# A change to a kernel

A Trainium2 kernel in raw Bass. Each change is traced through the code before it is run; then its result is given, and at the end why.

## The inputs

From the reference program:

~~~python
D_MODEL = 1024
BATCH = 1
SEQ = 256
DEPTH = 1
RET_HEADS = 4
RET_HEAD_DIM = D_MODEL // 2 // RET_HEADS
RET_WIDTH = RET_HEADS * RET_HEAD_DIM
RET_CHUNK = 128
DN_HEADS = 4
DN_HEAD_DIM = D_MODEL // 2 // DN_HEADS
DN_WIDTH = DN_HEADS * DN_HEAD_DIM
DN_CHUNK = 64
CONV_WIDTH = 4
ROPE_THETA = 10000.0
N_GROUPS = 4
EXPERTS_PER_GROUP = 8
N_EXPERTS = N_GROUPS * EXPERTS_PER_GROUP
TOP_K = 2
D_EXPERT = D_MODEL // 2
N_MOD = 6
NORM_EPS = 1e-6
IN_COLS = 4 * RET_WIDTH + 4 * DN_WIDTH + 2 * DN_HEADS
N_MIXERS = 4
EPS = 1e-6
POOL_WINDOWS = (2, 4, 8, 16)
POOL_GROUP = D_MODEL // len(POOL_WINDOWS)
S5_GROUP = 16
S5_GROUPS = D_MODEL // S5_GROUP
S5_STATE = 64
S5_DT_MIN = 1e-3
S5_DT_MAX = 1e-1
LRU_WIDTH = D_MODEL
LRU_BLOCKS = 4
LRU_BLOCK = LRU_WIDTH // LRU_BLOCKS
LRU_CONV = 4
LRU_C = 8.0
SB_HEADS = 16
SB_HEAD_DIM = D_MODEL // SB_HEADS
SB_Q_BLOCK = 128
FFN_HIDDEN = 2816
FFN_CONV = 3
_drawn_inputs = setup_inputs
def setup_inputs(seed=0):
    out = dict(first_inputs(seed))
    for name, value in second_inputs(seed + 1).items():
        if name != "x":
            out[name + "_2"] = value
    return out
def setup_inputs(seed=0):
    import zlib
    import numpy as np
    out = dict(_drawn_inputs(seed))
    spreads = {}
    factors = {'norm1_w': 3.449,
     'dn_norm_w': 4.595,
     'norm2_w': 3.37,
     'b_group': 23.52,
     'b_expert': 4.678,
     'final_norm_w': 102.77,
     'norm_mix_g_2': 74.585,
     'norm_ffn_g_2': 17.694,
     'pool_b_2': 123.33,
     'ffn_conv_b_2': 34.54}
    for name, (base, spread) in spreads.items():
        noise = np.random.default_rng([zlib.crc32(name.encode()), seed]).standard_normal(out[name].shape)
        drawn = base * np.exp(spread * noise) if base else spread * noise
        out[name] = __import__('jax').numpy.asarray(drawn.astype(out[name].dtype))
    for name, factor in factors.items():
        out[name] = (out[name] * factor).astype(out[name].dtype)
    return out
~~~

## The kernel

This version passes the check below. Parts that the changes do not touch are left out, as marked.

~~~python
from contextlib import ExitStack
import numpy as np
import concourse.bass as bass
from concourse import mybir
ALU = mybir.AluOpType
ACT = mybir.ActivationFunctionType
AX = mybir.AxisListType.X
F32 = mybir.dt.float32
F32R = mybir.dt.float32r
I32 = mybir.dt.int32
U32 = mybir.dt.uint32
R = 4
SLOTS = 64
NBLK = 256 // SLOTS
NE = 32
SPARE = 9999.0
MIDDLE = NE // 2
SMALL_LOADS = 12 * 16
WINDOWS = (2, 4, 8, 16)
class Tally:
    def __init__(self, sem):
        self.sem, self.n, self.at = sem, 0, {}
    def up(self, *name):
        self.n += 1
        if name:
            self.at[name] = self.n
        return self.sem, 1
    def now(self):
        return self.sem, self.n
    def of(self, *name):
        return self.sem, self.at[name]
class Banks:
    def __init__(self):
        self.turn, self.count, self.kept, self.at = 0, [0] * 8, set(), {}
    def next(self):
        turn = self.turn
        while turn % 8 in self.kept:
            turn += 1
        return turn % 8
    def take(self, name, keep):
        while self.turn % 8 in self.kept:
# ... lines 42 to 44 left out
        self.count[b] += 1
        self.at[name] = (b, self.count[b])
        if keep:
            self.kept.add(b)
        return b, self.count[b]
class Slots:
    def __init__(self):
        self.count, self.at, self.before, self.inside = {}, {}, {}, {}
    def place(self, name, s, transfers=1):
        self.count[s] = self.count.get(s, 0) + transfers
        self.before[name] = self.inside.get(s)
        self.inside[s] = name
        self.at[name] = (s, self.count[s])
class Route:
    def __init__(self, sem, p, jobs, done, bank_free, banks):
        self.p, self.jobs = p, jobs
        self.mm = done
        self.high_rows, self.low_rows, self.spread_ready = (sem(p + n) for n in ("high_rows", "low_rows", "spread_ready"))
        self.picked, self.silu_done = sem(p + "picked"), sem(p + "silu_done")
        self.bank_free, self.banks = bank_free, banks
    def drained(self, *name):
# ... lines 66 to 76 stand in the diff
    out["ident"] = np.eye(128)
    out["sel"] = np.repeat((p[:, None] % 32 == 0) * 1.0, 128, axis=1)
    out["nhalf"] = np.full((128, 1), -0.5)
    out["eps"] = np.full((128, 1), 1e-6)
    out["incl"] = (p[:, None] <= p[None, :]) * 1.0
    out["strict"] = (p[:, None] < p[None, :]) * 1.0
# ... lines 83 to 100 left out
    out["places"] = np.tile((np.arange(128) % SLOTS)[None], (128, 1))
# ... lines 102 to 104 left out
def late_constants():
# ... lines 106 to 108 left out
    for w in WINDOWS:
        count = np.minimum(t + 1, w)
        band = np.where((t - s >= 0) & (t - s < w), 1.0 / count, 0.0) - (t == s)
# ... lines 112 to 121 left out
def program(nc, I, out):
    where, n_const = layout()
    ctx = ExitStack()
    with ctx:
        def sb(name, shape, dt=F32):
            return ctx.enter_context(nc.sbuf_tensor(name, shape, dt))
        def sem(name):
            return ctx.enter_context(nc.semaphore(name))
# ... lines 130 to 142 left out
        MXr = sb("MX_r", [128, 2, 1024], F32R)
# ... lines 144 to 146 left out
        flag_i = sb("flag_i", [128, 1], I32)
# ... lines 148 to 154 left out
        RQr = room_a.enter_context(nc.sbuf_tensor("RQ_r", [128, 8, 256], F32R))
        with ExitStack() as room_h:
            hT = room_h.enter_context(nc.sbuf_tensor("hT", [128, 8, 256], F32))
        hTr = room_a.enter_context(nc.sbuf_tensor("hT_r", [128, 8, 256], F32R))
        CB = sa("consts2", [128, n_const - 258])
        part_ = sa("part", [128, 2, 512])
        stacks = sa("stacks", [128, 3, 128])
        WR = sa("WR", [128, 8, 36])
        room_a.close()
# ... lines 164 to 169 stand in the diff
            return C[:, a:a + n] if a < 258 else CB[:, a - 258:a - 258 + n]
        s_at = [0]
        def small(n):
            a = s_at[0]
            s_at[0] += n
# ... lines 175 to 252 left out
        pick = hT[:, 4:6, :].rearrange("p a b -> p (a b)")[:, 0:4 * SLOTS].rearrange("p (n e s) -> p n e s", e=2, n=2)
# ... lines 254 to 273 left out
        XTe = [flat_p[:, 2048 + 512 * i:2560 + 512 * i].rearrange("p (c s) -> p c s", c=8) for i in range(2)]
        HD = [flat_p[0:SLOTS, 3072 + 512 * i:3584 + 512 * i] for i in range(2)]
        HTe = [flat_p[:, 4096 + 256 * i:4352 + 256 * i].rearrange("p (c s) -> p c s", c=4) for i in range(2)]
        SL = [RQ[0:SLOTS, 2 * i:2 * i + 2, :].rearrange("p a b -> p (a b)") for i in range(2)]
        YG = RQ[:, 6:8, :].rearrange("p a b -> p (a b)")
        SPREAD = [RQr[:, 4 + i, :] for i in range(2)]
        YB = [MXr[:, i, :].rearrange("p (j c) -> p j c", j=2) for i in range(2)]
# ... lines 281 to 294 left out
        mm, vd, ad, gd = (Tally(sem(n)) for n in ("matmuls_done", "vector_done", "scalar_done", "gpsimd_done"))
        bank_free = [sem(f"bank_free{b}") for b in range(8)]
        banks = Banks()
        slots = [ring[:, i, :] for i in range(R)] + [arena[:, i, :] for i in range(3)]
        slot_full = [sem(f"slot_full{s}") for s in range(R + 3)]
        half_full = [sem(f"half_full{s}") for s in range(R + 3)]
        units = Slots()
        HIGH = 3
# ... lines 303 to 307 left out
        units.inside[HIGH] = ("high",)
        phase_a = dict(units.count)
        parts = [(kind, i, half) for kind, i in (("proj", 2), ("proj", 0), ("proj", 1), ("proj", 3), ("proj", 4))
                 for half in range(2)] + [("wo", j, half) for half in range(2) for j in range(2)]
        def part_views(s):
            kind, i, half = parts[s]
            slot, cs = units.at[kind, i][0], slice(2048 * half, 2048 * half + 2048)
            high = ring_r[:, HIGH, 2048 * (s % 2):2048 * (s % 2) + 2048]
            return ring[:, slot, cs], high, ring_r[:, slot, cs]
        moe_order = [("w1", 0), ("w3", 0), ("w1", 1), ("w3", 1)]
        for i in range(NE):
# ... lines 319 to 335 left out
        def drained(*name):
            b, k = banks.at[name]
            return bank_free[b], k
        (const_in, stacks_in, mods_in, consts2_in, x_in, early_in, small_in, finals_in, ffn_gain_in,
         stored) = (sem(n) for n in ("const_in", "stacks_in", "mods_in", "consts2_in", "x_in", "early_in", "small_in",
                                     "finals_in", "ffn_gain_in", "stored"))
        ada_half = sem("ada_half")
        crep_ready, rows_ready, qk_ready, vn_ready, dn_rows, x1_ready = (
            sem(n) for n in ("crep_ready", "rows_ready", "qk_ready", "vn_ready", "dn_rows", "x1_ready"))
        chosen, places_ready, ffn_rows, split_ready, act_ready = (
            sem(n) for n in ("chosen", "places_ready", "ffn_rows", "split_ready", "act_ready"))
        silu_c, qkv_act, qk_squared, softplus_step, qk_exp, exp_decay, head_sq = (
            sem(n) for n in ("silu_c", "qkv_act", "qk_squared", "softplus_step", "qk_exp", "exp_decay", "head_sq"))
        gate_exp, second_sq, mix_rows, w_high, tap_ready, act_high = (
            sem(n) for n in ("gate_exp", "second_sq", "mix_rows", "w_high", "tap_ready", "act_high"))
        pow_ready, gate_rows, decay_ready, masked_ready, rotated, ret_rows, z_weighted, angles = (
            sem(n) for n in ("pow_ready", "gate_rows", "decay_ready", "masked_ready", "rotated", "ret_rows",
                             "z_weighted", "angles"))
        ab_zeroed, chunk_ready_a, chunk_ready_v = sem("ab_zeroed"), sem("chunk_ready_a"), sem("chunk_ready_v")
        rows_made, gated, router_scaled, h2_rows = (sem(n) for n in ("rows_made", "gated", "router_scaled", "h2_rows"))
        overflow_known, shares_ready = sem("overflow_known"), sem("shares_ready")
        split_high, split_low, rows_high, rows_low, mixed_high, gate2_in = (
            sem(n) for n in ("split_high", "split_low", "rows_high", "rows_low", "mixed_high", "gate2_in"))
        first_sq, third_sq, weighted_half, pool_scaled = (sem(n) for n in ("first_sq", "third_sq", "weighted_half", "pool_scaled"))
        main = Route(sem, "", [(e, 0) for e in range(NE)], mm, bank_free, banks)
        more = Route(sem, "more_", [(e, blk) for e in range(NE) for blk in range(1, NBLK)],
# ... lines 362 to 367 stand in the diff
                b, k = banks.take(name, keep)
                if k > 1:
                    pe.wait_ge(bank_free[b], k - 1)
                return PS[b]
            def turn_over(n):
                b = banks.next()
                if banks.count[b]:
                    pe.wait_ge(bank_free[b], banks.count[b])
# ... lines 376 to 387 left out
            def four_chunks(ps, s, n, kind, first=False, final=False):
                half = parts[s][2]
                _, high, low = part_views(s)
                w = (low if kind == 1 else high).rearrange("p (k c) -> p k c", k=4)
                for k in range(4):
                    rows_k = hTr[:, 4 * half + k, tok(n)] if kind == 2 else row_high[half][:, k, tok(n)]
                    i = pe.matmul(ps[:, 0:512], rows_k, w[:, k, :], start=(first and k == 0), stop=(final and k == 3))
# ... lines 395 to 449 left out
            banks.kept.clear()
# ... lines 451 to 498 left out
            def project(s):
# ... lines 500 to 505 left out
                for n in range(2):
                    four_chunks(projected[seg][n], s, n, 0, first=(half == 0))
# ... lines 508 to 640 left out
            banks.kept.clear()
# ... lines 642 to 644 left out
            def w_out(n, j, g):
# ... lines 646 to 648 left out
                four_chunks(wo[n, j], s, n, 0, first=(g == 0))
# ... lines 650 to 690 left out
            banks.kept.clear()
# ... lines 692 to 704 left out
            def places():
                ps = take("places", 0)
                for i in range(4):
                    pe.wait_ge(places_ready, i + 1)
                    pe.matmul(ps[:, 0:NE], Q[i], flat[i // 2][:, i % 2, :], start=(i == 0),
                              stop=(i == 3)).then_inc(*mm.up("places", 0, i))
            def shares():
                ps = take("shares", 0)
                for i in range(4):
                    pe.wait_ge(shares_ready, i + 1)
                    pe.matmul(ps[:, 0:NE], Q[i], flat[i // 2][:, i % 2, :], start=(i == 0),
                              stop=(i == 3)).then_inc(*mm.up("shares", 0, i))
            def more_lists(blk):
                for name, ready in (("places", more_places_ready), ("shares", more_shares_ready)):
                    b, k = more.banks.take((name, blk), False)
                    if k > 1:
                        pe.wait_ge(more.bank_free[b], k - 1)
                    for i in range(4):
                        pe.wait_ge(ready, 4 * (blk - 1) + i + 1)
                        pe.matmul(PS[b][:, 0:NE], Q[i], flat[i // 2][:, i % 2, :], start=(i == 0),
                                  stop=(i == 3)).then_inc(*more.mm.up(name, blk, i))
            def aside():
                ps = take("fcol")
                pe.transpose(ps[:, 0:96], stacks[0:96, 1, :], ident[0:96, 0:96])
                pe.transpose(ps[:, 96:192], stacks[0:96, 2, :], ident[0:96, 0:96]).then_inc(*mm.up("fcol"))
            def behind_first():
                shares()
# ... lines 732 to 752 stand in the diff
        def expert_weights(E, kind, i):
            if E is main:
                return unit((kind, i), 1024 if kind == "w2" else 512), filled_half((kind, i)), filled((kind, i))
# ... lines 756 to 762 stand in the diff
                    pe.wait_ge(E.bank_free[b], k - 1)
                return PS[b]
            def picks(p):
                if E is main and p == 0:
                    pe.wait_ge(h2_rows, 2)
                pe.wait_ge(E.picked, 2 * p + 2)
                for g in range(2):
                    ps = take("pick", p, g)
                    for c in range(4 * g, 4 * g + 4):
                        o = 128 * (c % 4)
                        for n in range(2):
                            t = pe.matmul(ps[:, o:o + 128], XR[:, n, c * 128:(c + 1) * 128],
                                          pick[:, n, :, :].rearrange("p e s -> p (e s)"), start=(n == 0), stop=(n == 1))
                    t.then_inc(*E.mm.up("pick", p, g))
            def up(i):
                u1, half1, full1 = expert_weights(E, "w1", i)
                u3, half3, full3 = expert_weights(E, "w3", i)
                ps = take("up", i)
                for k in range(8):
                    if k % 4 == 0:
                        pe.wait_ge(*E.drained("pick", i // 2, k // 4))
                        pe.wait_ge(*(half1 if k == 0 else full1))
                    pe.matmul(ps[0:SLOTS, :], XTe[i % 2][:, k, :], u1[:, k, :], start=(k == 0), stop=(k == 7))
                    if k % 4 == 0:
                        pe.wait_ge(*(half3 if k == 0 else full3))
                    t = pe.matmul(ps[64:64 + SLOTS, :], XTe[i % 2][:, k, :], u3[:, k, :], start=(k == 0), stop=(k == 7))
                    if k == 3:
                        t.then_inc(*E.mm.up("up_half", i))
                t.then_inc(*E.mm.up("up", i))
            def turn_h(i):
                ps = take("turn_h", i)
                src = HD[i % 2].rearrange("s (p c) -> s c p", c=4)
                pe.wait_ge(*E.drained("up", i))
                for c in range(4):
                    t = pe.transpose(ps[:, c * SLOTS:(c + 1) * SLOTS], src[:, c, :], ident[0:SLOTS, 0:SLOTS])
                t.then_inc(*E.mm.up("turn_h", i))
            def down(i):
# ... lines 800 to 802 left out
                for k in range(4):
                    if k % 2 == 0:
                        pe.wait_ge(*(half2 if k == 0 else full2))
                    pe.matmul(ps[0:SLOTS, :], HTe[i % 2][:, k, :], u2[:, k, 0:512], start=(k == 0), stop=(k == 3))
                    t = pe.matmul(ps[64:64 + SLOTS, :], HTe[i % 2][:, k, :], u2[:, k, 512:1024],
# ... lines 808 to 811 left out
            def combine(i):
                if not acc:
                    for n in range(2):
                        for j in range(2):
                            acc.append(take("x2", n, j, keep=True))
                            pe.matmul(acc[-1][:, :], ident, X[:, n, 512 * j:512 * j + 512], start=True, stop=False)
                pe.wait_ge(E.spread_ready, i + 1)
                pe.wait_ge(E.low_rows, 2 * i + 2)
                final = E is main and i == NE - 1
                for n in range(2):
                    for j in range(2):
                        t = pe.matmul(acc[2 * n + j][:, :], SPREAD[i % 2][:, tok(n)], YB[i % 2][:, j, :], start=False, stop=final)
                        if final:
# ... lines 825 to 835 stand in the diff
                if E is main and i == NE - 1:
                    combine(i - 1)
# ... lines 838 to 846 stand in the diff
                    combine(i - 1)
# ... lines 848 to 853 stand in the diff
            band = w[:, 0:1536].rearrange("p (g c) -> p g c", g=4)
            w_pool = w[:, 2048:4096].rearrange("p (a b) -> p a b", b=256)
            pss = []
            pe.wait_ge(*filled(("mixer",)))
            pe.wait_ge(mix_rows, 1)
# ... lines 859 to 891 left out
            def three(ps, ah, al, bh, bl, first, final):
                pe.matmul(ps, ah, bh, start=first, stop=False)
# ... lines 894 to 927 left out
            acc = [take("out", a) for a in range(4)]
            for h in range(22, 33):
# ... lines 930 to 933 left out
                for k, a in turns if h < 32 else sorted(turns, key=lambda ka: ka[1]):
# ... lines 935 to 938 left out
                    i = three(acc[a][:, :], AH[:, kk, tok(n)], AL[:, kk, tok(n)], wh[:, k, js], wl[:, k, js],
# ... lines 940 to 944 left out
        def vector_program(ve):
            pow_at = [0]
            def full(*name):
                ve.wait_ge(*mm.of(*name))
                return PS[banks.at[name][0]]
            def free(*name):
                return bank_free[banks.at[name][0]], 1
# ... lines 952 to 970 left out
            def lower(s):
                src, high, low = part_views(s)
                ve.wait_ge(split_high, s + 1)
                ve.tensor_tensor(low, src, high.bitcast(F32), ALU.subtract).then_inc(split_low, 1)
# ... lines 975 to 977 left out
            def column_total(seg):
                s4 = seg_slot[seg]
                ve.wait_ge(*mm.of("columns", seg, 1))
                ps = PS[banks.at["columns", seg][0]][:, 0:16].rearrange("p (c r) -> p c r", c=8)
# ... lines 982 to 1218 left out
            for i in range(2):
                vector_pick(ve, main, i)
# ... lines 1221 to 1226 left out
            def places():
                ve.wait_ge(*vd.now())
                for i in range(4):
                    k, n = i // 2, i % 2
                    ve.tensor_scalar(Q[i], cst("places"), slot[:, k, n:n + 1], cst("ids")[:, i:i + 1], ALU.is_equal,
                                     ALU.mult).then_inc(places_ready, 1)
                ve.wait_ge(*mm.of("places", 0, 3))
                ps = PS[banks.at["places", 0][0]]
                ve.tensor_scalar(of_block(row_of, 0), ps[:, 0:NE], SPARE, None, ALU.add).then_inc(*free("places", 0))
            def of_block(to, blk):
                return to[:, :].rearrange("p (e b) -> p e b", b=NBLK)[:, :, blk]
            def share_masks():
                ve.wait_ge(*vd.now())
                for i in range(4):
                    k, n = i // 2, i % 2
                    ve.wait_ge(*mm.of("places", 0, i))
                    ve.tensor_scalar(Q[i], cst("places"), slot[:, k, n:n + 1], gate[:, k, n:n + 1], ALU.is_equal,
                                     ALU.mult).then_inc(shares_ready, 1)
            def shares():
                ve.wait_ge(*mm.of("shares", 0, 3))
                ve.tensor_copy(of_block(gate_of, 0), PS[banks.at["shares", 0][0]][:, 0:NE]).then_inc(*free("shares", 0))
            def more_lists(blk):
                ve.wait_ge(*(more_vd.now() if blk > 1 else vd.now()))
                ve.tensor_scalar(slot, slot, -float(SLOTS), None, ALU.add).then_inc(*more_vd.up())
                ve.wait_ge(*more_vd.now())
                for i in range(4):
                    k, n = i // 2, i % 2
                    ve.wait_ge(*(more.mm.of("shares", blk - 1, i) if blk > 1 else mm.of("shares", 0, i)))
                    ve.tensor_scalar(Q[i], cst("places"), slot[:, k, n:n + 1], cst("ids")[:, i:i + 1], ALU.is_equal,
                                     ALU.mult).then_inc(more_places_ready, 1)
                ve.wait_ge(*more.mm.of("places", blk, 3))
                b = more.banks.at["places", blk][0]
                ve.tensor_scalar(of_block(row_of, blk), PS[b][:, 0:NE], SPARE, None, ALU.add).then_inc(more.bank_free[b], 1)
                for i in range(4):
                    k, n = i // 2, i % 2
                    ve.tensor_scalar(Q[i], cst("places"), slot[:, k, n:n + 1], gate[:, k, n:n + 1], ALU.is_equal,
                                     ALU.mult).then_inc(more_shares_ready, 1)
                ve.wait_ge(*more.mm.of("shares", blk, 3))
                b = more.banks.at["shares", blk][0]
                ve.tensor_copy(of_block(gate_of, blk), PS[b][:, 0:NE]).then_inc(more.bank_free[b], 1)
            def gate_values():
                ve.tensor_reduce(cnt, full("sizes")[:, 0:32], AX, ALU.max).then_inc(*free("sizes"))
                ve.wait_ge(*drained("sizes"))
                ve.tensor_scalar(flag_i[:, :], cnt, SLOTS + 0.5, None, ALU.is_gt).then_inc(overflow_known, 1)
# ... lines 1271 to 1283 left out
            def behind_first():
                shares()
# ... lines 1286 to 1290 left out
                for i in range(2):
                    ve.tensor_copy(g2x[64 * i:64 * i + 64, :], gates[64 * i:64 * i + 64, 1, 512 * i:512 * i + 512]).then_inc(*vd.up("g2x"))
                ve.wait_ge(*vd.of("g2x"))
                ve.wait_ge(rows_made, 4)
            def aside():
# ... lines 1296 to 1312 stand in the diff
            if i > 1:
                ve.wait_ge(*E.mm.of("pick", i // 2 - 1, 1))
# ... lines 1315 to 1321 stand in the diff
            def free(*name):
                return E.bank_free[E.banks.at[name][0]], 1
            def up(i):
                ps = full("up", i)
                ve.wait_ge(E.silu_done, i + 1)
                if i > 1:
                    ve.wait_ge(*E.mm.of("turn_h", i - 2))
                ve.tensor_tensor(HD[i % 2], SL[i % 2], ps[64:64 + SLOTS, :], ALU.mult).then_inc(*free("up", i))
            def turn_h(i):
# ... lines 1331 to 1333 left out
                ve.tensor_copy(HTe[i % 2], ps[:, 0:4 * SLOTS].rearrange("p (c s) -> p c s", c=4)).then_inc(*free("turn_h", i))
            def gated_rows(i):
                col = NBLK * E.jobs[i][0] + E.jobs[i][1]
                if i > 1:
                    ve.wait_ge(*E.mm.of("combine", i - 2))
                ve.tensor_scalar(SPREAD[i % 2], rows, row_of[:, col:col + 1], None, ALU.is_equal).then_inc(E.spread_ready, 1)
                ps = full("down", i)
                if i:
                    ve.wait_ge(E.low_rows, 2 * i)
                ve.scalar_tensor_tensor(YG, ps[:, :], gate_of[:, col:col + 1], g2x, ALU.mult, ALU.mult).then_inc(*free("down", i))
            def low_part(i):
                for j in range(2):
                    own, other = slice(64 * j, 64 * j + 64), slice(64 - 64 * j, 128 - 64 * j)
# ... lines 1347 to 1360 stand in the diff
                    vector_pick(ve, E, i + 3)
                if i + 1 < end and not before_last:
                    up(i + 1)
# ... lines 1364 to 1370 stand in the diff
                    low_part(i)
                if before_last:
# ... lines 1373 to 1378 stand in the diff
                ve.wait_ge(*filled(("mixer",)))
            ve.tensor_tensor(w, w, v_psc[:, 256 * g:256 * g + 256].unsqueeze(1).to_broadcast([128, 2, 256]),
                             ALU.mult).then_inc(pool_scaled, 1)
        def vector_last(ve, full, free, newton):
            def weighted(n):
# ... lines 1384 to 1463 left out
            def lower(h):
# ... lines 1465 to 1467 left out
                low = WL[:, h % 2, :].rearrange("p (c n) -> p c n", n=src.shape[2])
                ve.tensor_tensor(low, src, dst.bitcast(F32), ALU.subtract).then_inc(split_ready, 1)
            def convolve(h):
                for a in range(2):
                    m, y, ps = h + 22 * a, TH[:, 2 * (h % 4) + a, :], PS[banks.at["fin", h, a][0]]
# ... lines 1473 to 1498 left out
        def scalar_program(ac):
            def full(*name):
                ac.wait_ge(*mm.of(*name))
                return PS[banks.at[name][0]]
            def free(*name):
                return bank_free[banks.at[name][0]], 1
# ... lines 1505 to 1544 left out
            def higher(s):
                kind, i, _ = parts[s]
                src, high, _ = part_views(s)
                ac.wait_ge(*filled((kind, i)))
                if s > 1:
                    ac.wait_ge(*mm.of("part", s - 2))
                ac.copy(high, src).then_inc(split_high, 1)
# ... lines 1552 to 1684 left out
            ac.wait_ge(*drained("columns", 3))
            scalar_rows(ac, main, 0)
            ac.wait_ge(*vd.of("eg"))
            ac.activation(eg, eg, ACT.Exp).then_inc(gate_exp, 1)
            ac.wait_ge(*vd.of("e2"))
            ac.activation(e2, e2, ACT.Exp).then_inc(gate_exp, 1)
# ... lines 1691 to 1704 stand in the diff
                if c % 4 == 0:
                    ac.wait_ge(*E.mm.of("pick", p, c // 4))
                b = E.banks.at["pick", p, c // 4][0]
                i = ac.activation(XT2[:, :, c, :], PS[b][:, 128 * (c % 4):128 * (c % 4) + 128].rearrange("p (e s) -> p e s", e=2),
# ... lines 1709 to 1715 stand in the diff
                if i > 1:
                    ac.wait_ge(*E.drained("up", i - 2))
                ac.activation(SL[i % 2], ps[0:SLOTS, :], ACT.Silu).then_inc(E.silu_done, 1)
            def high(i):
                if i > 1:
                    ac.wait_ge(*E.mm.of("combine", i - 2))
                ac.wait_ge(*E.drained("down", i))
# ... lines 1723 to 1732 stand in the diff
                if i % 2 == 0 and i + 2 < end:
                    scalar_rows(ac, E, i // 2 + 1)
                high(i)
                if before_last:
# ... lines 1737 to 1742 stand in the diff
                              accum_out=ss[:, 2 * n + 1:2 * n + 2]).then_inc(first_sq, 1)
                ac.wait_ge(weighted_half, n + 1)
                ac.activation(MX[:, n, col_range(0)], full("x2", n, 0)[:, :], ACT.Square,
                              accum_out=ss[:, 2 * n:2 * n + 1]).then_inc(*free("x2", n, 0))
                ac.wait_ge(*drained("x2", n, 0))
# ... lines 1748 to 1753 left out
            def high(h):
# ... lines 1755 to 1767 left out
            high(0)
            high(1)
# ... lines 1770 to 1792 left out
            for h in range(22):
                high(h + 2)
# ... lines 1795 to 1799 left out
            for h in range(22, 31):
                high(h + 2)
# ... lines 1802 to 1810 left out
        def gpsimd_program(po):
# ... lines 1812 to 1914 left out
            for j in range(4):
                po.tensor_scalar(rows[:, 64 * j:64 * j + 64], cst("places")[:, 0:64], 64.0 * j, None, ALU.add).then_inc(rows_made, 1)
# ... lines 1917 to 1931 left out
        def sync_program(sp):
            def used(name):
                if name == ("high",):
                    return mm.of("wo", 1, 1)
                kind, i = name
                if kind == "ada":
                    return mm.of("ada", i)
                if kind == "dn":
                    return mm.of("dn", i, 3)
                if kind == "proj":
                    return mm.of("proj", i, 1)
                if kind == "wo":
                    return mm.of("wo", 1, i)
                return mm.of("down" if kind == "w2" else "up", i)
            def used_half(name):
                kind = name[0]
                if kind in ("w1", "w3", "w2"):
                    return mm.of("down_half" if kind == "w2" else "up_half", name[1])
                return used(name)
            def load(name, src):
                s, _ = units.at[name]
                if units.before[name]:
                    sp.wait_ge(*used(units.before[name]))
                inner = src.shape[2]
                dst = slots[s][:, 0:src.shape[1] * inner].rearrange("p (a b) -> p a b", b=inner)
                sp.dma_start(dst, src).then_inc(slot_full[s], 16)
            def small_load(dst, src):
                sp.dma_start(dst, src).then_inc(small_in, 16)
# ... lines 1960 to 1964 left out
            def load_in(kind, seg, col):
                load((kind, seg), w_in[:, :, col:col + 512])
            load_ada(0)
            sp.wait_ge(stacks_in, 32)
# ... lines 1969 to 1972 left out
            sp.dma_start(last[:, 0:4, :], w_ada[:, 0:4, 1536:2048]).then_inc(ada_half, 16)
            sp.dma_start(last[:, 4:8, :], w_ada[:, 4:8, 1536:2048]).then_inc(slot_full[s], 16)
# ... lines 1975 to 1977 left out
            sp.wait_ge(ab_zeroed, 1)
            sp.dma_start(AB[:, :, 0:8], w_in[:, :, 4096:4104]).then_inc(early_in, 16)
            sp.dma_start(alog, I["a_log"][0, :].partition_broadcast(128)).then_inc(early_in, 16)
            sp.dma_start(dtb, I["dt_bias"][0, :].partition_broadcast(128)).then_inc(early_in, 16)
            sp.dma_start(CB[:, :], I["consts"][:, 258:n_const]).then_inc(consts2_in, 16)
            small_load(dnw, I["dn_norm_w"][0, :].partition_broadcast(128))
            sp.dma_start(posi[:, :], I["positions"].rearrange("b (n p) -> p (b n)", p=128),
# ... lines 1985 to 2012 left out
            def expert(kind, e):
                w, c = chunks[kind]
                return w[e].rearrange("(p c) n -> p c n", c=c)
            def load_halves(*names):
                for half in range(2):
                    for name in names:
# ... lines 2019 to 2023 left out
                        if old is None or old[0] == "dn":
                            sp.wait_ge(*mm.of("o1"))
                            sp.wait_ge(*vd.of("head_sum", 4))
                            sp.wait_ge(ret_rows, 2)
                        else:
                            sp.wait_ge(*(used(old) if half else used_half(old)))
                        if half:
                            sp.dma_start(dst[:, a:, :], src[:, a:, :]).then_inc(slot_full[s], 16)
                        else:
                            sp.dma_start(dst[:, 0:a, :], src[:, 0:a, :]).then_inc(half_full[s], 16)
# ... lines 2034 to 2040 left out
            for i in range(MIDDLE - 1):
                load_rest(i)
            load_halves(("w2", MIDDLE - 1))
            sp.wait_ge(overflow_known, 1)
            some = sp.value_load(flag_i[0:1, 0:1], min_val=0, max_val=1)
# ... lines 2046 to 2051 stand in the diff
                    if i:
                        sp.wait_ge(*more.mm.of("down" if kind == "w2" else "up", i - 1))
                    sp.dma_start(ring[:, s, :].rearrange("p (a b) -> p a b", b=src.shape[2]), src).then_inc(more_full[s], 16)
                load_more(0, 0)
                load_more(1, 0)
                for i in range(N):
                    if i + 1 < N:
                        load_more(0, i + 1)
                        load_more(1, i + 1)
                    load_more(2, i)
# ... lines 2062 to 2067 stand in the diff
                load_rest(i)
            s, _ = units.at["mixer",]
            sp.wait_ge(*used(units.before["mixer",]))
            sp.dma_start(slots[s][:, 0:1536], I["late"]).then_inc(slot_full[s], 16)
            sp.dma_start(slots[s][:, 2048:4096].rearrange("p (a b) -> p a b", b=256),
                         I["pool_w_2"][0].rearrange("g (c p) d -> p (g c) d", p=128)).then_inc(slot_full[s], 16)
            def wait_before(name):
                old = units.before[name]
                if old == ("mixer",):
                    sp.wait_ge(*mm.of("pooled", 1, 1))
                elif old[0] in ("fin", "fout"):
                    h = 2 * old[1] + 1 if old[0] == "fin" else min(22 + 2 * old[1] + 1, 32)
                    sp.wait_ge(split_ready, h + 1)
                else:
                    sp.wait_ge(*used(old))
            for u in range(11):
# ... lines 2084 to 2086 left out
                for a in range(2):
                    sp.dma_start(dst[:, :, a, :], w_f[:, :, a, 256 * u:256 * u + 256]).then_inc(slot_full[s], 16)
            for u in range(6):
# ... lines 2090 to 2092 left out
                sp.dma_start(slots[s][:, 0:1024 * nk].rearrange("p (a b) -> p a b", b=1024),
# ... lines 2094 to 2124 left out
def kernel(**inputs):
# ... lines 2126 to 2134 left out
    for name, a in given.items():
        arrays[f"in_{name}_dram"] = a
        aps[name] = nc.dram_tensor(f"in_{name}_dram", a.shape, _mybir.dt.from_np(a.dtype), kind="ExternalInput").ap()
    o = nc.dram_tensor("out_0_dram", (1, 256, 1024), F32, kind="ExternalOutput").ap()
# ... lines 2139 to 2141 left out
~~~

## The check

Each version is built for the chip and then run in the instruction-level simulator with its race detector on. The run must end, and the outputs must be finite and agree with the reference within bounds. A version can fail by a data race, a semaphore race, a deadlock, NaN or inf, wrong values, a read of memory that it has not written, or a refusal by the build. The simulator fills memory that was never written with NaN and refuses most reads of bytes that still belong to an earlier tile.

## Change 1, to the kernel above

~~~diff
--- before.py
+++ after.py
@@ -66,11 +66,9 @@
         b, k = self.banks.at[name]
         return self.bank_free[b], k
 def weights_after(i):
-    if i == MIDDLE - 1:
-        return MIDDLE, MIDDLE + 1
     if i == NE - 2:
         return (NE - 1,)
-    return (i + 2,) if i + 2 < NE - 1 and i != MIDDLE - 2 else ()
+    return (i + 2,) if i + 2 < NE - 1 else ()
 def constants():
     p = np.arange(128)
     out = {}
@@ -164,6 +162,8 @@
         AH, AL = (sb(k, [128, 22, 256], F32R) for k in ("act_h", "act_l"))
         WH, WL = (sb(k, [128, 2, 2048], F32R) for k in ("w_h", "w_l"))
         HH, HL = (sb(k, [128, 8, 256], F32R) for k in ("h_h", "h_l"))
+        held = nc.dram_tensor("held", (128, 1024), F32, kind="Internal").ap()
+        held_r = nc.dram_tensor("held_r", (128, 1280), F32, kind="Internal").ap()
         PS = [ctx.enter_context(nc.psum_tensor(f"ps{i}", [128, 512], F32)) for i in range(8)]
         def cst(name):
             a, n = where[name]
@@ -362,6 +362,7 @@
                      Tally(sem("more_matmuls_done")), [sem(f"more_bank_free{b}") for b in range(8)], Banks())
         more_full, more_used = [sem(f"more_full{i}") for i in range(3)], {}
         more_vd = Tally(sem("more_vector_done"))
+        spilled, restored = sem("spilled"), sem("restored")
         more_places_ready, more_shares_ready = sem("more_places_ready"), sem("more_shares_ready")
         def tensor_program(pe):
             def take(*name, keep=False):
@@ -732,21 +733,22 @@
                 gate_total(10, late_part[0])
                 gate_total(11, late_part[1])
             acc = []
-            tensor_experts(pe, main, acc, 0, MIDDLE, aside, places, behind_first)
-            pe.wait_ge(overflow_known, 1)
-            some = pe.value_load(flag_i[0:1, 0:1], min_val=0, max_val=1)
-            with pe.If(some > 0):
-                for b in range(8):
-                    if b not in banks.kept:
-                        pe.wait_ge(bank_free[b], banks.count[b])
-                more.banks.kept |= banks.kept
-                for blk in range(1, NBLK):
-                    more_lists(blk)
-                tensor_experts(pe, more, acc, 0, len(more.jobs), None, None, None)
-                for b in range(8):
-                    if more.banks.count[b]:
-                        pe.wait_ge(more.bank_free[b], more.banks.count[b])
-            tensor_experts(pe, main, acc, MIDDLE, NE, None, None, None)
+            def middle():
+                pe.wait_ge(overflow_known, 1)
+                some = pe.value_load(flag_i[0:1, 0:1], min_val=0, max_val=1)
+                with pe.If(some > 0):
+                    for b in range(8):
+                        if b not in banks.kept:
+                            pe.wait_ge(bank_free[b], banks.count[b])
+                    more.banks.kept |= banks.kept
+                    for blk in range(1, NBLK):
+                        more_lists(blk)
+                    tensor_experts(pe, more, acc, len(more.jobs), None, None, None, None)
+                    for b in range(8):
+                        if more.banks.count[b]:
+                            pe.wait_ge(more.bank_free[b], more.banks.count[b])
+                    pe.wait_ge(restored, 64)
+            tensor_experts(pe, main, acc, NE, aside, places, behind_first, middle)
             turn_over(11)
             banks.kept.clear()
             tensor_last(pe, take, turn_over)
@@ -756,7 +758,7 @@
             s = ("w1", "w3", "w2").index(kind)
             full = (more_full[s], 16 * (i + 1))
             return ring[:, s, :].rearrange("p (a b) -> p a b", b=1024 if kind == "w2" else 512), full, full
-        def tensor_experts(pe, E, acc, low, high, aside, before_first, behind_first):
+        def tensor_experts(pe, E, acc, high, aside, before_first, behind_first, middle):
             def take(*name, keep=False):
                 b, k = E.banks.take(name, keep)
                 if k > 1:
@@ -825,11 +827,11 @@
                             t.then_inc(*mm.up("x2", n, j))
                 if not final:
                     t.then_inc(*E.mm.up("combine", i))
-            picks(low // 2)
+            picks(0)
             if before_first:
                 before_first()
-            up(low)
-            for i in range(low, high):
+            up(0)
+            for i in range(high):
                 before_last = E is main and i == NE - 2
                 if i + 1 < high and not before_last:
                     up(i + 1)
@@ -838,9 +840,9 @@
                 turn_h(i)
                 if i % 2 == 0 and i + 2 < high:
                     picks(i // 2 + 1)
-                if behind_first and i == low:
+                if behind_first and i == 0:
                     behind_first()
-                if i > low and not (E is main and i >= NE - 2):
+                if i > 0 and not (E is main and i >= NE - 2):
                     combine(i - 1)
                 down(i)
                 if before_last:
@@ -848,6 +850,8 @@
                     up(i + 1)
                 if aside and i == 3:
                     aside()
+                if middle and i == MIDDLE - 1:
+                    middle()
             combine(high - 1)
         def tensor_last(pe, take, turn_over):
             w = slots[units.at["mixer",][0]]
@@ -1296,17 +1300,18 @@
                 ve.tensor_copy(fcol, full("fcol")[:, 0:192]).then_inc(*free("fcol"))
                 ve.wait_ge(finals_in, 48)
                 ve.tensor_tensor(v_pb, v_pb, v_psc, ALU.mult).then_inc(*vd.up("bias_scaled"))
-            vector_experts(ve, main, 0, MIDDLE, aside, places, gate_values, behind_first)
-            ve.wait_ge(overflow_known, 1)
-            some = ve.value_load(flag_i[0:1, 0:1], min_val=0, max_val=1)
-            with ve.If(some > 0):
-                ve.wait_ge(*mm.of("combine", MIDDLE - 1))
-                for blk in range(1, NBLK):
-                    more_lists(blk)
-                ve.wait_ge(*more.drained("shares", NBLK - 1))
-                vector_experts(ve, more, 0, len(more.jobs), None, None, None, None)
-                ve.wait_ge(*more.mm.now())
-            vector_experts(ve, main, MIDDLE, NE, None, None, None, None)
+            def middle():
+                ve.wait_ge(overflow_known, 1)
+                some = ve.value_load(flag_i[0:1, 0:1], min_val=0, max_val=1)
+                with ve.If(some > 0):
+                    ve.wait_ge(spilled, 64)
+                    for blk in range(1, NBLK):
+                        more_lists(blk)
+                    ve.wait_ge(*more.drained("shares", NBLK - 1))
+                    vector_experts(ve, more, len(more.jobs), None, None, None, None, None)
+                    ve.wait_ge(*more.mm.now())
+                    ve.wait_ge(restored, 64)
+            vector_experts(ve, main, NE, aside, places, gate_values, behind_first, middle)
             vector_last(ve, full, free, newton)
         def vector_pick(ve, E, i):
             expert, blk = E.jobs[i]
@@ -1315,7 +1320,7 @@
             ve.scalar_tensor_tensor(pick[:, :, i % 2, :], place_of[:, :, expert:expert + 1].to_broadcast([128, 2, SLOTS]),
                                     SPARE - SLOTS * blk, mid(cst("places")[:, 0:SLOTS]), ALU.add,
                                     ALU.is_equal).then_inc(E.picked, 1)
-        def vector_experts(ve, E, first, end, aside, places, gate_values, behind_first):
+        def vector_experts(ve, E, end, aside, places, gate_values, behind_first, middle):
             def full(*name):
                 ve.wait_ge(*E.mm.of(*name))
                 return PS[E.banks.at[name][0]]
@@ -1347,14 +1352,14 @@
                     ve.wait_ge(E.high_rows, 2 * i + j + 1)
                     ve.tensor_tensor(YB[i % 2][other, j, :], YG[own, :], YB[i % 2][own, j, :].bitcast(F32),
                                      ALU.subtract).then_inc(E.low_rows, 1)
-            if E is main and first == 0:
+            if E is main:
                 places()
                 gate_values()
             else:
-                vector_pick(ve, E, first)
-                vector_pick(ve, E, first + 1)
-            up(first)
-            for i in range(first, end):
+                vector_pick(ve, E, 0)
+                vector_pick(ve, E, 1)
+            up(0)
+            for i in range(end):
                 before_last = E is main and i == NE - 2
                 if i % 2 == 0 and i + 2 < end:
                     vector_pick(ve, E, i + 2)
@@ -1364,7 +1369,7 @@
                 turn_h(i)
                 if before_last:
                     low_part(i - 1)
-                if behind_first and i == first:
+                if behind_first and i == 0:
                     behind_first()
                 gated_rows(i)
                 if not (E is main and i == NE - 3):
@@ -1373,6 +1378,8 @@
                     up(i + 1)
                 if aside and i == 3:
                     aside()
+                if middle and i == MIDDLE - 1:
+                    middle()
         def pool_weights(ve, g):
             w = slots[units.at["mixer",][0]][:, 2048 + 512 * g:2560 + 512 * g].rearrange("p (c d) -> p c d", c=2)
             if g == 0:
@@ -1691,14 +1698,15 @@
             def aside():
                 ac.wait_ge(*vd.of("g2x"))
                 ac.dma_start(v_ffn, I["norm_ffn_g_2"][0, :].partition_broadcast(128)).then_inc(ffn_gain_in, 16)
-            scalar_experts(ac, main, 0, MIDDLE, aside)
-            ac.wait_ge(overflow_known, 1)
-            some = ac.value_load(flag_i[0:1, 0:1], min_val=0, max_val=1)
-            with ac.If(some > 0):
-                ac.wait_ge(*mm.of("combine", MIDDLE - 1))
-                scalar_experts(ac, more, 0, len(more.jobs), None)
-                ac.wait_ge(*more.mm.now())
-            scalar_experts(ac, main, MIDDLE, NE, None)
+            def middle():
+                ac.wait_ge(overflow_known, 1)
+                some = ac.value_load(flag_i[0:1, 0:1], min_val=0, max_val=1)
+                with ac.If(some > 0):
+                    ac.wait_ge(spilled, 64)
+                    scalar_experts(ac, more, len(more.jobs), None, None)
+                    ac.wait_ge(*more.mm.now())
+                    ac.wait_ge(restored, 64)
+            scalar_experts(ac, main, NE, aside, middle)
             scalar_last(ac, full, free, row_squares)
         def scalar_rows(ac, E, p):
             for c in range(8):
@@ -1709,7 +1717,7 @@
                                   ACT.Identity, scale=modc[:, 3, c:c + 1], bias=modc[:, 2, c:c + 1])
                 if c % 4 == 3:
                     i.then_inc(E.bank_free[b], 1)
-        def scalar_experts(ac, E, first, end, aside):
+        def scalar_experts(ac, E, end, aside, middle):
             def up(i):
                 ac.wait_ge(*E.mm.of("up", i))
                 ps = PS[E.banks.at["up", i][0]]
@@ -1723,10 +1731,10 @@
                 for j in range(2):
                     own = slice(64 * j, 64 * j + 64)
                     ac.copy(YB[i % 2][own, j, :], YG[own, :]).then_inc(E.high_rows, 1)
-            if E is not main or first:
-                scalar_rows(ac, E, first // 2)
-            up(first)
-            for i in range(first, end):
+            if E is not main:
+                scalar_rows(ac, E, 0)
+            up(0)
+            for i in range(end):
                 before_last = E is main and i == NE - 2
                 if i + 1 < end and not before_last:
                     up(i + 1)
@@ -1737,6 +1745,8 @@
                     up(i + 1)
                 if aside and i == 4:
                     aside()
+                if middle and i == MIDDLE - 1:
+                    middle()
         def scalar_last(ac, full, free, row_squares):
             def squares(n):
                 ac.activation(MX[:, n, col_range(1)], full("x2", n, 1)[:, :], ACT.Square,
@@ -2046,6 +2056,17 @@
             with sp.If(some > 0):
                 sp.wait_ge(*mm.of("down", MIDDLE - 1))
                 N = len(more.jobs)
+                sp.wait_ge(main.spread_ready, MIDDLE)
+                sp.wait_ge(main.low_rows, 2 * MIDDLE)
+                sp.wait_ge(*main.drained("up", MIDDLE))
+                for g in range(2):
+                    sp.wait_ge(*main.drained("pick", MIDDLE // 2, g))
+                aside = [(held_r[:, 0:1024], MXr[:, (MIDDLE - 1) % 2, :].bitcast(F32)), (held_r[:, 1024:1280], SPREAD[(MIDDLE - 1) % 2].bitcast(F32)),
+                         (held[0:SLOTS, 0:512], HD[MIDDLE % 2]),
+                         (held[:, 512:1024], XTe[(MIDDLE + 1) % 2].rearrange("p c s -> p (c s)"))]
+                for there, here in aside:
+                    sp.dma_start(there, here).then_inc(spilled, 16)
+                sp.wait_ge(spilled, 64)
                 def load_more(s, i):
                     kind = ("w1", "w3", "w2")[s]
                     src = expert(kind, more.jobs[i][0])
@@ -2062,6 +2083,9 @@
                 sp.wait_ge(*more.mm.now())
                 for s in range(3):
                     sp.wait_ge(more_full[s], 16 * N)
+                for there, here in aside:
+                    sp.dma_start(here, there).then_inc(restored, 16)
+                sp.wait_ge(restored, 64)
             for k in weights_after(MIDDLE - 1):
                 load_halves(("w1", k), ("w3", k))
             for i in range(MIDDLE, NE):
~~~

### Trace

**Step 1. The hunks in order.**
- `weights_after`: the special cases at `MIDDLE - 1` and `MIDDLE - 2` go. 14 gives (16,) and 15 gives (17,).
- New Internal DRAM tensors `held` (128×1024) and `held_r` (128×1280), both F32.
- New semaphores `spilled` and `restored`.
- PE: one call over 0..31, with the overflow block in `middle()`, run at i == 15 after `down(15)`. It ends with `pe.wait_ge(restored, 64)`.
- `tensor_experts`: `low` becomes 0 and `middle` is added.
- Vector and scalar: the same shape. `wait_ge(*mm.of("combine", 15))` becomes `wait_ge(spilled, 64)`, and `restored` is awaited at the end.
- SP: four new waits, four spill DMAs, and four restoring DMAs after the overflow run.

**Step 2. Arities.** The PE main call passes `NE, aside, places, behind_first, middle` into `high, aside, before_first, behind_first, middle`. The `more` call passes 96 and four Nones. Vector `more` passes 96 and five Nones for `end, aside, places, gate_values, behind_first, middle`. Scalar passes `NE, aside, middle`, or 96 and two Nones. All match.

**Step 3. What is live on PE at the middle?** Trip 14: `up(15)`, `turn_h(14)`, `picks(8)` for experts 16 and 17, `combine(13)`, `down(14)`. Trip 15: `up(16)`, `turn_h(15)`, no picks, `combine(14)`, `down(15)`, `middle()`. Trip 16 then runs `up(17)`, `turn_h(16)`, `picks(9)`, `combine(15)`, `down(16)`.

Needed afterwards from before the middle are therefore XTe[1] (expert 17), HD[0] (expert 16), and SPREAD[1] with YB[1] (combine 15). XTe[0] was used by `up(16)`, HTe[1] by `down(15)`, and the `pick` tile by `picks(8)`.

The list saves `MXr[:, 15 % 2]`, `SPREAD[15 % 2]`, `HD[16 % 2]` and `XTe[17 % 2]`, which is exactly this set.

**Step 4. Does vector or scalar carry anything else across?** Vector trip 15 runs `up(16)`, `turn_h(15)`, `gated_rows(15)`, `low_part(15)`. SL[0] is consumed in `up(16)` and YG in `low_part(15)`. Scalar trip 15 runs `up(16)` and `high(15)`; `scalar_rows(8)` ran in trip 14. Next, `up(17)` refills SL[1] from PSUM, and `gated_rows(16)` rewrites YG. `row_of` and `gate_of` are written by overflow only in columns of blocks 1 to 3. Nothing is missing.

**Step 5. Are the spill reads ordered after their writers?** YB[1] takes high halves from scalar and low halves from vector. Vector waits `E.high_rows, 2 * i + j + 1` before each low write, so `main.low_rows >= 32` covers both.

SPREAD[1] is the sixteenth `spread_ready`. HD[0] is written by the instruction that increments the bank of `("up", 16)`, awaited by `main.drained("up", MIDDLE)`. XTe[1] is written by scalar, with the increment at c = 3 and c = 7; SP awaits both g for p = 8. These names exist, because PE has traced all 32 experts by then.

All producers lie ahead of each engine's own `middle()`, so SP's waits can be met.

**Step 6. Can overflow work overwrite a buffer before the spill has read it, or before main has?** Vector and scalar wait `spilled, 64`: four DMAs of 16 on one semaphore, with the full total awaited. The Trainium skill's DMA page says only the full count means that the data landed, and 64 requires every share of all four.

SPREAD[0] and YB[0] were read by `combine(14)`, whose wait was formerly implied by combine 15. SP first waits `mm.of("down", MIDDLE - 1)`, and `combine(14)` is issued before `down(15)`. The TensorE page states that matmuls complete in program order, so spilled implies combine 14. The same wait covers HTe[0], the pick tile and XTe[0].

**Step 7. Weights.** With the new order, w1/w3 of 16 follow w2 of 14, then comes w2 of 15, then the overflow test, then w1/w3 of 17. Overflow loads write `ring[:, 0..2]`. Is a unit there still unread? `up(16)` precedes `down(15)` on PE, and SP waited for `down(15)`, so 16's w1/w3 and 15's w2 are consumed. w2 of 16 and both of 17 are not yet issued. After the block, `for k in weights_after(MIDDLE - 1)` loads 17, and `load_rest(16)` follows in the range.

The placing lines 319 to 335 and the body of `load_rest` are left out. `weights_after` remains the shared function, but how those lines call it is not visible.

**Step 8. PSUM.** `acc` was filled at `combine(0)` and its four banks are kept. PE waits every other bank to `banks.count[b]`: down 14, up 16, turn_h 15 and down 15 are all freed by work ahead of the other engines' middles. `more.banks.kept |= banks.kept` keeps overflow out of the accumulators. Its combines use `start=False`, and `final` is false, so the groups stay open for combine 15 onward. At the end PE waits all `more.bank_free`, so main may reuse the banks.

**Step 9. Restoring.** SP waits `more.mm.now()`, the last overflow combine. Every overflow write to XTe, HD, SPREAD or YB has a reader among those matmuls, so writers and readers have finished. The four DMAs go back with `restored` reaching 64, and SP, PE, vector and scalar all wait for it. `turn_h(16)`, `up(17)` and `combine(15)` read only after that. `held` rows 64 to 127 of columns 0:512 are neither written nor read. The reads of `held` follow `sp.wait_ge(spilled, 64)`.

Can the new waits form a cycle? Vector and scalar wait `more.mm.now()` after finishing all overflow work. PE waits `restored` after issuing all its own. SP restores once those matmuls and its loads are done. No loop closes.

**Step 10. Operands of the new DMAs.** `MXr[:, 1, :].bitcast(F32)` is 128×1024 into `held_r[:, 0:1024]`. SPREAD is 128×256 into 1024:1280, HD is 64×512, and XTe flattens from a contiguous 512 columns. Does a cast arise? The DMA page ties casts to GpSimd, and says that an F32R destination always casts; both sides here are F32 after bitcast, so the copies are plain and allowed on SP. The bits restored are values already written as F32R. Whether a builder check on F32R matmul inputs objects to a DMA written as F32 is something the Trainium skill does not say. Partition starts are 0 and the runs are contiguous, so descriptors are few.

**Step 11. Remaining indices.** In `more`, `picks(0)`, `up(0)` and `range(96)` reproduce the old loops with low 0. `vector_pick` for 16 and 17 now comes in trip 14, with its wait on pick 7. Main counters `picked`, `silu_done`, `low_rows` and `spread_ready` are untouched by `more`, which has its own with prefix `more_`.

When no expert overflows, `spilled` and `restored` are never waited on outside the If.

**Step 12. Weighing.** No fault was found. The riskiest new access is the reuse of YB[1] and SPREAD[1] between `down(15)` and `combine(15)`; `ve.wait_ge(spilled, 64)`, `ac.wait_ge(spilled, 64)` and `pe.wait_ge(restored, 64)` close it. The remaining doubts are the unseen placing lines and a possible builder objection to F32 DMA into F32R storage. The forecast is that the version passes.

Verdict before the run: it passes the check (chance of passing: 83 in 100).

### Result

The version passed the check. It also gave the right result on a Trainium2 chip.

## Why change 1 passed

A near version was refused by the build:

~~~text
ValueError: only gpsimd can initiate dmas that cast (dtypes that differ, or float32r to float32r), but attempted to cast in_=AP(tensor=SBTensorHandle(name='MX_r', shape=VecI64([128, 2, 1024]), dtype=dt.float32r, base_partition=0, manual_sbuf_range=None, manual_base_name=None, donated_from=None), offset=1024, ap=[[2048, 128], [1, 1024]], const_val=None, runtime_checks=(), dep_tracking_offset=None) to out=AP(tensor=DRamTensorHandle(name='held_r', shape=VecI64([128, 1280]), dtype=dt.float32r, base_partition=0, manual_sbuf_range=None, manual_base_name=None, donated_from=None), offset=0, ap=[[1280, 128], [1, 1024]], const_val=None, runtime_checks=(), dep_tracking_offset=None)
[cut]
~~~

From that version to this one:

~~~diff
--- before.py
+++ after.py
@@ -164,5 +164,5 @@
         HH, HL = (sb(k, [128, 8, 256], F32R) for k in ("h_h", "h_l"))
         held = nc.dram_tensor("held", (128, 1024), F32, kind="Internal").ap()
-        held_r = nc.dram_tensor("held_r", (128, 1280), F32R, kind="Internal").ap()
+        held_r = nc.dram_tensor("held_r", (128, 1280), F32, kind="Internal").ap()
         PS = [ctx.enter_context(nc.psum_tensor(f"ps{i}", [128, 512], F32)) for i in range(8)]
         def cst(name):
@@ -2062,5 +2062,5 @@
                 for g in range(2):
                     sp.wait_ge(*main.drained("pick", MIDDLE // 2, g))
-                aside = [(held_r[:, 0:1024], MXr[:, (MIDDLE - 1) % 2, :]), (held_r[:, 1024:1280], SPREAD[(MIDDLE - 1) % 2]),
+                aside = [(held_r[:, 0:1024], MXr[:, (MIDDLE - 1) % 2, :].bitcast(F32)), (held_r[:, 1024:1280], SPREAD[(MIDDLE - 1) % 2].bitcast(F32)),
                          (held[0:SLOTS, 0:512], HD[MIDDLE % 2]),
                          (held[:, 512:1024], XTe[(MIDDLE + 1) % 2].rearrange("p c s -> p (c s)"))]
~~~

The place where it could most easily have broken is the spill of the two float32r buffers. `sp.dma_start(there, here)` is issued by SP, and the near version's message states the rule: "only gpsimd can initiate dmas that cast (dtypes that differ, or float32r to float32r)". The Trainium skill's DMA page agrees: casts are SWDGE only, and a float32r destination always casts.

The near version declared `held_r` as F32R and copied `MXr[:, (MIDDLE - 1) % 2, :]` unchanged. The message names exactly that pair: `MX_r` at offset=1024 into `held_r`, ap [[1280, 128], [1, 1024]]. Here `held_r` is F32 and both float32r sources carry `.bitcast(F32)`, so spill and restore are plain copies. The restores reuse the same pairs reversed, so their destinations are F32 as well.

The other risk is state live across the middle: `XTe[1]`, `HD[0]`, `SPREAD[1]`, `YB[1]`. All four are listed in `aside`. `ve.wait_ge(spilled, 64)` and `ac.wait_ge(spilled, 64)` hold back the overflow writers, and `pe.wait_ge(restored, 64)` holds back the later readers.

The spill runs only if an expert overflows; whether the checked input takes that branch is not shown, so its execution counts as not run.

The trace in hindsight. Steps 3, 6 and 9 decided the ordering, and step 10 the DMA type. Step 1 is false: "SP: four new waits". The code issues five before the spills (`spread_ready`, `low_rows`, `up`, and `pick` twice), then `spilled`, and `restored` at the end, seven in all; nothing later rests on it.

Step 7 rests partly on left-out lines: `load_rest` and the unit placing. The build accepts the bitcast DMAs, which settles step 10's doubt for these DMAs between `held_r` (Internal) and the float32r tiles. The placing doubt is settled for the path that ran; if the overflow branch was not taken, its orderings rest on the trace alone.

To carry over. When a change spills float32r SBUF tiles to DRAM through SP, check that both ends of every DMA, restores included, are viewed as F32, since a float32r-to-float32r copy counts as a cast. Then check that each buffer live across the block that the block overwrites is saved, and that its writers wait for the full `spilled` count.
